# A change to a kernel

A Trainium2 kernel in Tile for eight cores. Each change is traced through the code before it is run; then its result is given, and at the end why.

## The inputs

From the reference program:

~~~python
D_MODEL = 1024
BATCH = 1
SEQ = 1024
DEPTH = 1
DEC_BATCH = 1
DEC_SEQ = 1024
PAST_LEN = 128
MIX_W = D_MODEL
POOL_W = MIX_W // 2
N_POOL = 4
POOL_GROUP = POOL_W // N_POOL
POOL_WINDOWS = (2, 4, 8, 16)
HEAD_DIM = 64
N_HEADS = (MIX_W - POOL_W) // HEAD_DIM
N_KV = 2
GROUP = N_HEADS // N_KV
Q_W = N_HEADS * HEAD_DIM
KV_W = N_KV * HEAD_DIM
IN_W = POOL_W + Q_W + 2 * KV_W
AX_DIM = HEAD_DIM // 2
ROPE_THETA = 10000.0
GRID_W = 64
Q_BLOCK = 128
D_FF = ((8 * D_MODEL // 3 + 255) // 256) * 256
PLE_DIM = 256
EPS = 1e-6
kernel_name = "hybrid_pool_gqa_axial_encoder"
_drawn_inputs = setup_float32
def setup_float32(seed: int = 0) -> dict:
    key = jax.random.key(0)
    ks = jax.random.split(key, 24)
    f32 = jnp.float32
    def nrm(k, shape, scale):
        return jax.random.normal(k, shape, f32) * scale
    def gain(k, shape):
        return 1.0 + 0.05 * jax.random.normal(k, shape, f32)
    return {
        "x_prompt": nrm(ks[0], (BATCH, SEQ, D_MODEL), 1.0),
        "x_sample": nrm(ks[1], (DEC_BATCH, DEC_SEQ, D_MODEL), 1.0),
        "p_prompt": nrm(ks[2], (DEPTH, BATCH, SEQ, PLE_DIM), 1.0),
        "p_sample": nrm(ks[3], (DEPTH, DEC_BATCH, DEC_SEQ, PLE_DIM), 1.0),
        "ln_mix_pre": gain(ks[4], (DEPTH, D_MODEL)),
        "ln_mix_post": gain(ks[5], (DEPTH, D_MODEL)),
        "w_in": nrm(ks[6], (DEPTH, D_MODEL, IN_W), D_MODEL ** -0.5),
        "pool_w": nrm(ks[7], (DEPTH, N_POOL, POOL_GROUP, POOL_GROUP), POOL_GROUP ** -0.5),
        "pool_scale": gain(ks[8], (DEPTH, POOL_W)),
        "q_norm": gain(ks[9], (DEPTH, HEAD_DIM)),
        "k_norm": gain(ks[10], (DEPTH, HEAD_DIM)),
        "w_out": nrm(ks[11], (DEPTH, MIX_W, D_MODEL), MIX_W ** -0.5),
        "ln_ffn_pre": gain(ks[12], (DEPTH, D_MODEL)),
        "ln_ffn_post": gain(ks[13], (DEPTH, D_MODEL)),
        "w_gate": nrm(ks[14], (DEPTH, D_MODEL, D_FF), D_MODEL ** -0.5),
        "w_up": nrm(ks[15], (DEPTH, D_MODEL, D_FF), D_MODEL ** -0.5),
        "w_down": nrm(ks[16], (DEPTH, D_FF, D_MODEL), D_FF ** -0.5),
        "w_ple_proj": nrm(ks[17], (DEPTH, PLE_DIM, D_MODEL), PLE_DIM ** -0.5),
        "w_ple_gate": nrm(ks[18], (DEPTH, D_MODEL, D_MODEL), D_MODEL ** -0.5),
        "b_ple_gate": nrm(ks[19], (DEPTH, D_MODEL), 0.02),
    }
def setup_float32(seed=0):
    import zlib
    import numpy as np
    out = dict(_drawn_inputs(seed))
    spreads = {}
    factors = {'q_norm': 8.0, 'k_norm': 8.0, 'b_ple_gate': 29.053}
    for name, (base, spread) in spreads.items():
        noise = np.random.default_rng([zlib.crc32(name.encode()), seed]).standard_normal(out[name].shape)
        drawn = base * np.exp(spread * noise) if base else spread * noise
        out[name] = __import__('jax').numpy.asarray(drawn.astype(out[name].dtype))
    for name, factor in factors.items():
        out[name] = (out[name] * factor).astype(out[name].dtype)
    return out
def setup_inputs():
    return {k: jnp.asarray(v).astype(jnp.bfloat16) for k, v in setup_float32(0).items()}
~~~

## The kernel

This version passes the check below. Parts that the changes do not touch are left out, as marked.

~~~python
import contextlib
import numpy as np
# ... lines 3 to 10 stand in the diff
ALU = mybir.AluOpType
ACT = mybir.ActivationFunctionType
AX = mybir.AxisListType
_SHARD = ("core_a", "core_b", "hbm")
EPS = 1e-6
WINDOWS = (2, 4, 8, 16)
MSCALE = 256.0
# ... lines 18 to 22 left out
def _tables():
# ... lines 24 to 27 left out
    ang = np.concatenate([row[:, None] * inv, col[:, None] * inv], axis=-1).astype(np.float32)
# ... lines 29 to 36 left out
    for g, w in enumerate(WINDOWS):
        lo = np.clip(t - w // 2, 0, 1023)
        hi = np.clip(t + (w - 1 - w // 2), 0, 1023)
        cnt[:, g, :] = (1.0 / (hi - lo + 1)).reshape(8, 128)
    mask = np.ones((8, 32), np.float32)
    mask[0, 0:8] = 0
    mask[0, 16:24] = 0
# ... lines 44 to 49 stand in the diff
    rope_d = nc.inline_tensor(rope_np, name="rope_tab")
    cnt_d = nc.inline_tensor(cnt_np.astype(np.float16), name="cnt_tab")
    mask_d = nc.inline_tensor(mask_np.reshape(256, 1), name="mask_tab")
    ones_d = nc.inline_tensor(np.full((1, 4096), MSCALE, np.float16), name="ones_tab")
    id16_d = nc.inline_tensor(np.eye(128, dtype=np.float16), name="ident_tab")
    xs = [ins["x_prompt"], ins["x_sample"]]
    ps = [ins["p_prompt"], ins["p_sample"]]
# ... lines 57 to 59 left out
    ET = mybir.EngineType
    pid = nc.partition_id()
    with contextlib.ExitStack() as stack, (
        tc.sbuf_pool(name="wr", bufs=8)) as wr, (
        tc.sbuf_pool(name="cst", bufs=1)) as cst, (
        tc.sbuf_pool(name="act", bufs=1)) as act, (
        tc.sbuf_pool(name="tmp", bufs=2)) as tmp, (
        tc.psum_pool(name="ps", bufs=1)) as ps_pool, (
        tc.manual_schedule(engines={ET.PE, ET.SP, ET.Activation, ET.DVE, ET.Pool})):
        ph1 = stack.enter_context(contextlib.ExitStack())
# ... lines 70 to 77 stand in the diff
        for i in range(9):
            nc.tensor.matmul(wps[:, 0, :], lhsT=warm[:, 0:128], rhs=warm[:], start=True, stop=True)
        nc.scalar.preload_act_table(ACT.Exp)
        x_sb = act.tile([128, 2, 1024], BF, name="x_sb")
        for t in range(2):
            nc.sync.dma_start(out=x_sb[:, t, :], in_=xs[t][0, bass.ds(pid * 128, 128), :])
        id16 = cst.tile([128, 128], F16, name="id16")
        nc.scalar.dma_start(out=id16[:], in_=id16_d[:, :])
        g8 = cst.tile([8, 2, 128], BF, name="g8")
        nc.scalar.dma_start(out=g8[:, 0, :], in_=ins["ln_mix_pre"][0].rearrange("(a b) -> a b", a=8))
        qkn = cst.tile([128, 2, 64], BF, name="qkn")
        nc.scalar.dma_start(out=qkn[:, 0, :], in_=ins["k_norm"][0].partition_broadcast(128))
        rope = cst.tile([128, 128], F32, name="rope")
        nc.scalar.dma_start(out=rope[:], in_=rope_d[bass.ds(pid * 128, 128), :])
        nc.scalar.dma_start(out=qkn[:, 1, :], in_=ins["q_norm"][0].partition_broadcast(128))
        xh_sb = tmp.tile([128, 1024], BF, name="xh_sb", tag="h", bufs=2)[0:32, :]
        why = "pid is in range(8)"
        left = nc.s_assert_within((pid > 0) * (pid * 128 - 8), 0, 1016, skip_runtime_bounds_check_because=why)
        right = nc.s_assert_within((pid < 7) * (pid * 128 + 128), 0, 1016, skip_runtime_bounds_check_because=why)
# ... lines 97 to 100 left out
        nc.gpsimd.dma_start(out=hmask[:], in_=mask_d[bass.ds(pid * 32, 32), :])
        def wtile(src, ncols, pool=None, bufs=None):
            pool = pool or wr
            t_ = pool.tile([128, 4096], BF, name="wr", tag="wr")
            v = t_[:, 0:src.shape[1] * ncols].rearrange("p (a n) -> p a n", n=ncols)
            d = nc.sync.dma_start(out=v, in_=src)
            return v, d
        w_in_r = w_in.rearrange("(ko p) n -> p ko n", p=128)
        wkv, _ = wtile(w_in_r[:, :, 1024:1280], 256)
        kaug = p1.tile([65, 8, 2, 2, 128], F16, name="kaug")
        nc.sync.dma_start(out=kaug[64:65].rearrange("o r g t k -> o (r g t k)"), in_=ones_d[:, :])
        icnt = p1.tile([128, 4, 128], F16, name="icnt")
        nc.sync.dma_start(out=icnt[:].rearrange("p a b -> p (a b)"), in_=cnt_d[bass.ds(pid, 1), :].flatten().partition_broadcast(128))
        wq = wr.tile([128, 4096], BF, name="wr", tag="wr").rearrange("p (a n) -> p a n", n=512)
        for hf in range(2):
            nc.sync.dma_start(out=wq[:, 4 * hf:4 * hf + 4, :], in_=w_in_r[:, 4 * hf:4 * hf + 4, 512:1024])
        nc.sync.dma_start(out=g8[:, 1, :], in_=ins["ln_ffn_pre"][0].rearrange("(a b) -> a b", a=8))
        p_sb = p1.tile([128, 2, 256], BF, name="p_sb")
        for t in range(2):
            nc.sync.dma_start(out=p_sb[:, t, :], in_=ps[t][0, 0])
        wu, _ = wtile(w_in_r[:, :, 0:512], 512)
        ones = cst.tile([128, 128], F16, name="ones")
        nc.vector.memset(ones[:], 1.0)
        onesb = cst.tile([1, 128], BF, name="onesb")
        nc.vector.memset(onesb[:], 1.0)
        mhalf = cst.tile([128, 8], F32, name="mhalf")
        nc.vector.memset(mhalf[:], -0.5)
        vaug = p1.tile([128, 8, 2, 2, 65], BF, name="vaug")
        mine_v = p1.tile([128, 2, 2, 65], BF, name="mine_v")
        nc.vector.memset(mine_v[:, :, :, 64:65], 1.0)
        idb = cst.tile([128, 128], BF, name="idb")
        nc.vector.tensor_copy(idb[:], id16[:])
        def vtile():
            return tmp.tile([128, 16], F32, name="var", tag="var", bufs=4)
        def sstile():
            return tmp.tile([128, 2], F32, name="ss", tag="ss", bufs=6)
        def square(src, acc, parts=128):
            junk = tmp.tile([128, 1024], BF, name="junk", tag="junk", bufs=1)[0:parts, 0:src.free_size()]
            nc.scalar.activation(junk, src, ACT.Square, accum_out=acc)
        def power(v, parts=128, n=1):
            r = tmp.tile([128, 8], F32, name="rstd", tag="rstd", bufs=6)[0:parts, 0:n]
            nc.gpsimd.tensor_tensor(out=r, in0=v, in1=mhalf[0:parts, 0:n], op=ALU.pow)
            return r
        def mean_eps(ss, eps):
            v = vtile()
            nc.vector.tensor_scalar(out=v[:, 0:1], in0=ss[:, 0:1], scalar1=1.0 / 1024, scalar2=eps, op0=ALU.mult, op1=ALU.add)
            nc.vector.scalar_tensor_tensor(out=v[:, 1:2], in0=ss[:, 1:2], scalar=1.0 / 1024, in1=v[:, 0:1], op0=ALU.mult, op1=ALU.add)
            return v[:, 1:2]
        hT = p1.tile([128, 8, 2, 144], F16, name="hT")
        gT = cst.tile([128, 2, 8], F32, name="gT")
        def gain_T(i):
            pg8 = pbank([128, 8], BF, tag="o", bufs=1)
            nc.tensor.transpose(pg8[:], g8[:, i, :], idb[0:8, 0:8])
            nc.vector.tensor_copy(gT[:, i, :], pg8[:])
        def x_T(t):
            pt = pbank([128, 8, 128], BF)
            for k in range(8):
                nc.tensor.transpose(pt[:, k, :], x_sb[:, t, k * 128:(k + 1) * 128], idb[:])
            for hf in range(2):
                ks = slice(hf * 4, hf * 4 + 4)
                nc.vector.tensor_tensor(out=hT[:, ks, t, 8:136], in0=pt[:, ks, :], in1=gT[:, 0, ks].unsqueeze(2).to_broadcast([128, 4, 128]), op=ALU.mult)
        gain_T(0)
        ssx = sstile()
        for t in range(2):
            x_T(t)
            square(x_sb[:, t, :], ssx[:, t:t + 1])
        epsx = cst.tile([128, 2], F32, name="epsx")
        vx = vtile()[:, 0:2]
        nc.vector.tensor_scalar(out=vx, in0=ssx[:], scalar1=1.0 / 1024, scalar2=EPS, op0=ALU.mult, op1=ALU.add)
        nc.vector.tensor_scalar(out=epsx[:], in0=vx, scalar1=EPS, scalar2=None, op0=ALU.mult)
        rx = power(vx, n=2)
        def table(i, sc):
            C = cst.tile([128, 64], F32, name=f"C{i}")
            S = cst.tile([128, 64], F32, name=f"S{i}")
            gn = qkn[:, i, :]
            nc.vector.scalar_tensor_tensor(out=C[:], in0=gn, scalar=sc, in1=rope[:, 0:64], op0=ALU.mult, op1=ALU.mult)
            gp = gn.rearrange("p (i two) -> p i two", two=2)
            Sv = S[:].rearrange("p (i two) -> p i two", two=2)
            rv = rope[:, 64:128].rearrange("p (i two) -> p i two", two=2)
            for a in range(2):
                nc.vector.scalar_tensor_tensor(out=Sv[:, :, a], in0=gp[:, :, 1 - a], scalar=sc, in1=rv[:, :, a], op0=ALU.mult, op1=ALU.mult)
# ... lines 182 to 188 stand in the diff
            C, S = tab
            n = na * nb
            sh = [128, na, nb, 64]
            hsh = [128, na, nb, 32]
            V = nc.vector
            def v4(t_):
                return t_[:, 0:n * 64].rearrange("p (a b d) -> p a b d", a=na, d=64)
# ... lines 196 to 203 stand in the diff
            V.tensor_reduce(out=ss[:, 0:n], in_=sq[:, 0:n * 64].rearrange("p (h d) -> p h d", d=64), axis=AX.X, op=ALU.add)
            v = vtile()
            V.scalar_tensor_tensor(out=v[:, 0:n].rearrange("p (a b) -> p a b", a=na), in0=ss[:, 0:n].rearrange("p (a b) -> p a b", a=na),
                                   scalar=1.0 / 64, in1=eps_ap.unsqueeze(2).to_broadcast([128, na, nb]), op0=ALU.mult, op1=ALU.add)
            y = power(v[:, 0:n], n=n)
            V.tensor_tensor(out=v4(t1), in0=src, in1=bc(C[:], sh), op=ALU.mult)
            for a in range(2):
                V.tensor_tensor(out=h4(v4(t2), a), in0=h4(src, 1 - a), in1=bc(S2[:, :, a], hsh), op=ALU.mult)
            eng.tensor_tensor(out=t1[:, 0:n * 64], in0=t1[:, 0:n * 64], in1=t2[:, 0:n * 64], op=ALU.add)
            eng.tensor_tensor(out=out, in0=v4(t1), in1=y.rearrange("p (a b) -> p a b", a=na).unsqueeze(3).to_broadcast(sh), op=ALU.mult)
        tab_k = table(0, 1.0)
        mine_k = p1.tile([128, 2, 128], F16, name="mine_k")
        mine_ka = p1.tile([64, 2, 2, 128], F16, name="mine_ka")
        every = p1.tile([128, 8, 2, 128], F16, name="every")
        pkv = pbank([128, 2, 256], tag="o", bufs=1)
# ... lines 219 to 221 left out
        kro = tmp.tile([128, 2, 2, 64], F16, name="kro", tag="kro", bufs=1)
        pk_src = pkv[:, :, 0:128].rearrange("p t (g d) -> p t g d", g=2)
        ksq = rope_square(pk_src, 2, 2)
        for t in range(2):
            nc.scalar.activation(mine_v[:, t, :, 0:64], pkv[:, t, 128:256].rearrange("p (g d) -> p g d", g=2), ACT.Copy, scale=rx[:, t:t + 1])
        rope_norm(pk_src, ksq, 2, 2, tab_k, epsx[:], kro[:], nc.vector)
        tab_q = table(1, 0.125)
        qT = p1.tile([128, 2, 4, 128], F16, name="qT")
        qaug = p1.tile([65, 2, 2, 2, 2, 128], F16, name="qaug")
        pqs = [None, None]
        def q_proj(t, k0, k1):
            if k0 == 0:
                pqs[t] = pbig([128, 2, 512])
            for k in range(k0, k1):
                nc.tensor.matmul(pqs[t][:, 0, :], lhsT=hT[:, k, t, 8:136], rhs=wq[:, k, :], start=(k == 0), stop=(k == 7))
        def q_view(t):
            return pqs[t][:, 0, :].rearrange("p (a h d) -> p a h d", a=1, d=64)
# ... lines 239 to 244 stand in the diff
            for j in range(4):
                nc.tensor.transpose(pqt[:, j, :], qro[:, j, :, :].rearrange("p g d -> p (g d)"), id16[:])
            nc.scalar.copy(qT[:, t, :, :], pqt[:])
            for g in range(2):
                nc.vector.tensor_copy(qaug[0:64, t, :, g, :, :], qT[g * 64:(g + 1) * 64, t, :, :].rearrange("p (h j) k -> p h j k", h=2))
        for i in range(3):
            nc.tensor.matmul(wps[:, 0, :], lhsT=warm[:, 0:128], rhs=warm[:], start=True, stop=True)
        q_proj(0, 0, 8)
        ssh = sstile()[0:32, 0:1]
        square(xh_sb, ssh, 32)
        qsq0 = rope_square(q_view(0), 1, 8)
        pk = pbank([128, 2, 128], F16)
        for t in range(2):
            nc.tensor.transpose(pk[:, t, :], kro[:, t, :, :].rearrange("p g d -> p (g d)"), id16[:])
        pka = pbank([128, 2, 2, 128], F16)
        for g in range(2):
            for t in range(2):
                nc.tensor.transpose(pka[0:64, g, t, :], kro[:, t, g, :], id16[:])
        nc.vector.tensor_copy(mine_k[:], pk[:])
        nc.scalar.copy(mine_ka[:], pka[0:64])
        vh = vtile()[0:32, 0:1]
        nc.vector.tensor_scalar(out=vh, in0=ssh, scalar1=1.0 / 1024, scalar2=EPS, op0=ALU.mult, op1=ALU.add)
        ue = p1.tile([128, 4, 288], F32, name="ue")
        rb = p1.tile([128, 2, 144], F32, name="rb")
        GB = [list(range(8))]
        with tc.collective(replica_groups=GB, shared_outs=[every[:], kaug[0:64], vaug[:]], sems=3) as cc:
            inc = cc.remote_dma_broadcast_einops(every[:].rearrange("p r t k -> p r (t k)"), mine_k[:].rearrange("p t k -> p (t k)"), remote_sem=cc.sems[0], repeat="R p f -> S p R f")
            inc = cc.remote_dma_broadcast_einops(kaug[0:64].rearrange("p r g t k -> p r (g t k)"), mine_ka[:].rearrange("p g t k -> p (g t k)"), remote_sem=cc.sems[1], repeat="R p f -> S p R f")
            inc = cc.remote_dma_broadcast_einops(vaug[:].rearrange("p r t g d -> p r (t g d)"), mine_v[:].rearrange("p t g d -> p (t g d)"), remote_sem=cc.sems[2], repeat="R p f -> S p R f")
            trigger = cc.last_trigger
            rh = power(vh, 32)
            ph = pbank([128, 8, 32], BF)
            for k in range(8):
                nc.tensor.transpose(ph[:, k, :], xh_sb[:, k * 128:(k + 1) * 128], idb[0:32, 0:32])
            phv = ph[:].rearrange("p k (t s e) -> p k t s e", t=2, s=2)
            for t in range(2):
                for s in range(2):
# ... lines 282 to 288 stand in the diff
            for t in range(2):
                nc.vector.tensor_scalar(out=dg[:, t, :], in0=id16[:], scalar1=rx[:, t:t + 1], scalar2=None, op0=ALU.mult)
            nc.vector.tensor_scalar(out=dg[0:32, 2, 0:32], in0=id16[0:32, 0:32], scalar1=rhm[:], scalar2=None, op0=ALU.mult)
            pT = p1.tile([128, 2, 2, 128], BF, name="pT")
            ppt = pbank([128, 2, 2, 128], BF)
            for t in range(2):
                for k in range(2):
                    nc.tensor.transpose(ppt[:, t, k, :], p_sb[:, t, k * 128:(k + 1) * 128], idb[:])
            nc.scalar.copy(pT[:], ppt[:])
            def u_proj(g):
# ... lines 299 to 310 stand in the diff
                nc.tensor.matmul(prb[:, t * 128:(t + 1) * 128], lhsT=ones[:], rhs=dg[:, t, :], start=True, stop=True)
            nc.tensor.matmul(prb[:, 256:288], lhsT=ones[0:32, :], rhs=dg[0:32, 2, 0:32], start=True, stop=True)
            nc.scalar.copy(rb[:, :, 8:136], prb[:, 0:256].rearrange("p (t e) -> p t e", t=2))
# ... lines 314 to 322 stand in the diff
        poolw = p1.tile([128, 4, 128], BF, name="poolw")
        wpp, first = wtile(w_pp.rearrange("(ko p) n -> p ko n", p=128), 1024)
        nc.sync.dma_start(out=poolw[:], in_=ins["pool_w"][0].rearrange("g c d -> c g d"))
        tc.add_manual_dep(first.ins, trigger.ins.name, mybir.DependencyInfo(mybir.DependencyClass.Sync, mybir.DependencyReason.DATA), reason="the exchange goes first")
        pscale = p1.tile([128, 512], BF, name="pscale")
        nc.sync.dma_start(out=pscale[:], in_=ins["pool_scale"][0].partition_broadcast(128))
        w_out_r = w_out.rearrange("(ko p) n -> p ko n", p=128)
        wo = [wtile(w_out_r[:, 4 * i:4 * i + 4, :], 1024)[0] for i in range(2)]
        gains = {}
        gains["ln_mix_post"] = cst.tile([128, 1024], BF, name="ln_mix_post")
        nc.sync.dma_start(out=gains["ln_mix_post"][:], in_=ins["ln_mix_post"][0].partition_broadcast(128))
        bple = cst.tile([1, 1024], BF, name="bple")
        nc.sync.dma_start(out=bple[:], in_=ins["b_ple_gate"][0:1, :])
# ... lines 336 to 338 left out
        def load_gu(i, pg=None, pu=None):
            n = min(512, 2816 - 512 * i)
            wgt.append(wtile(wg_r[:, :, 512 * i:512 * i + n], n, pg)[0])
            wut.append(wtile(wu_r[:, :, 512 * i:512 * i + n], n, pu)[0])
        for i in range(3):
            load_gu(i)
        mixT = act.tile([128, 8, 2, 128], BF, name="mixT")
# ... lines 346 to 351 stand in the diff
                sh = max(1, w // 4)
                lo, hi = w // 2, 144 - (w // 2 - 1)
                a = p1.tile([128, 4, 2, 144], F32, name="a", tag="a", bufs=2)
                src = prev if g == 0 else prev[:, 1:5 - g]
                if g == 0:
                    i0, i1 = src[:, :, :, lo - 1:hi - 1], src[:, :, :, lo:hi]
                else:
                    i0, i1 = src[:, :, :, lo - sh:hi - sh], src[:, :, :, lo + sh:hi + sh]
                for t in range(2):
                    nc.gpsimd.tensor_tensor(out=a[:, 0:4 - g, t, lo:hi], in0=i0[:, :, t], in1=i1[:, :, t], op=ALU.add)
                md = tmp.tile([128, 2, 128], F32, name="md", tag="md", bufs=2)
# ... lines 363 to 369 stand in the diff
            nc.tensor.matmul(py[:], lhsT=poolws[:, g, :], rhs=mT[:, g, :, :], start=True, stop=True)
            nc.scalar.copy(mixT[:, g, :, :], py[:])
        e_sb = act.tile([128, 2, 1024], BF, name="e_sb")
        def e_proj(t, hf):
            pe = pbank([128, 512])
            for k in range(2):
                nc.tensor.matmul(pe[:], lhsT=pT[:, t, k, :], rhs=wpp[:, k, hf * 512:(hf + 1) * 512], start=(k == 0), stop=(k == 1))
            nc.scalar.mul(e_sb[:, t, hf * 512:(hf + 1) * 512], pe[:], 0.5)
        pmaxs = [tmp.tile([128, 2, 2, 2], F32, name=f"pmax{n}", tag="pmax", bufs=4) for n in range(4)]
        def s_unit(n, j2, c):
            t, h = n // 2, n % 2
            sp = pbig([128, 2, 512])
# ... lines 382 to 384 left out
            nc.vector.tensor_reduce(out=pmaxs[n][:, c, :, j2], in_=sp[:], axis=AX.X, op=ALU.max)
        negms = [None] * 4
        def neg_max(n):
            mx = tmp.tile([128, 4], F32, name="mx", tag="mx", bufs=2)
            nc.vector.tensor_tensor(out=mx[:].rearrange("p (g j) -> p g j", g=2), in0=pmaxs[n][:, 0], in1=pmaxs[n][:, 1], op=ALU.max)
            negms[n] = tmp.tile([128, 4], F16, name="negm", tag="negm", bufs=2)
            nc.vector.tensor_scalar(out=negms[n][:], in0=mx[:], scalar1=-1.0 / MSCALE, scalar2=None, op0=ALU.mult)
        def m_row(n):
            t, h = n // 2, n % 2
            pm = pbank([128, 512])
            for i in range(4):
# ... lines 396 to 402 stand in the diff
            pend = []
            def pv(kb, PT):
                for i in range(4):
                    nc.tensor.matmul(po[:, i, :], lhsT=PT[:, i, :], rhs=vaug[:, kb, t, i // 2, :], start=(kb == 0 and i == 0), stop=(kb == 7 and i == 3), skip_group_check=True)
            for kb in range(8):
                st = pbank([128, 2, 256])
                for g in range(2):
                    nc.tensor.matmul(st[:, g, :], lhsT=kaug[0:65, kb, g, t, :], rhs=qaug[0:65, t, h, g].rearrange("p j k -> p (j k)"), start=True, stop=True)
                PT = p1.tile([128, 4, 128], BF, name="PT", tag="PT", bufs=6)
                nc.scalar.activation(PT[:].rearrange("p j k -> p (j k)"), st[:].rearrange("p g k -> p (g k)"), ACT.Exp)
                pend.append((kb, PT))
                if len(pend) > LAG:
                    pv(*pend.pop(0))
                yield
            for a_ in pend:
                pv(*a_)
            rs = tmp.tile([128, 4], F32, name="rs", tag="rs", bufs=2)
            nc.vector.reciprocal(rs[:].unsqueeze(2), po[:, :, 64:65])
            nc.vector.tensor_tensor(out=attns[t][:, :, 2 * h:2 * h + 2, :], in0=po[:, :, 0:64].rearrange("p (g j) d -> p g j d", g=2),
                                    in1=rs[:].rearrange("p (g j) -> p g j", g=2).unsqueeze(3).to_broadcast([128, 2, 2, 64]), op=ALU.mult)
        def attn_T(n):
            t, h = n // 2, n % 2
            pa = pbank([128, 2, 128], BF)
            for g in range(2):
                nc.tensor.transpose(pa[:, g, :], attns[t][:, g, 2 * h:2 * h + 2, :].rearrange("p j d -> p (j d)"), idb[:])
            for g in range(2):
                nc.scalar.copy(mixT[:, 4 + 2 * g + h, t, :], pa[:, g, :])
        def chain():
# ... lines 431 to 501 stand in the diff
            i, o = b // 4, (b % 4) * 128
            n = nt * 128
            for a, w in enumerate((wgt, wut)):
                for k in range(8):
                    nc.tensor.matmul(pg[:, a, 0:n], lhsT=w[i][:, k, o:o + 128], rhs=h2T[:, k, t0:t0 + nt, :].rearrange("p t e -> p (t e)"), start=(k == 0), stop=(k == 7))
            th = tmp.tile([128, 256], F32, name="th", tag="th", bufs=3)
            nc.scalar.activation(th[:, 0:n], pg[:, 0, 0:n], ACT.Tanh, scale=0.5)
            sg = tmp.tile([128, 256], F32, name="sg", tag="sg", bufs=3)
            nc.vector.scalar_tensor_tensor(out=sg[:, 0:n], in0=th[:, 0:n], scalar=1.0, in1=pg[:, 0, 0:n], op0=ALU.add, op1=ALU.mult)
            nc.vector.tensor_tensor(out=aT[:, b, t0:t0 + nt, :].rearrange("p t e -> p (t e)"), in0=pg[:, 1, 0:n], in1=sg[:, 0:n], op=ALU.mult)
# ... lines 512 to 552 stand in the diff
        wr2 = stack.enter_context(tc.sbuf_pool(name="wr2", bufs=5, reuse_waits="tile"))
        for i in range(3, 5):
            load_gu(i, wr2, wr2)
        load_gu(5, wr2, wr)
        wd_r = w_down.rearrange("(ko p) n -> p ko n", p=128)
        wd = []
        for i in range(6):
            n = min(4, 22 - 4 * i)
            wd.append(wtile(wd_r[:, 4 * i:4 * i + n, :], 1024)[0])
        gains["ln_ffn_post"] = p2.tile([128, 1024], BF, name="ln_ffn_post")
        nc.sync.dma_start(out=gains["ln_ffn_post"][:], in_=ins["ln_ffn_post"][0].partition_broadcast(128))
        wpg_r = w_pg.rearrange("(ko p) n -> p ko n", p=128)
        wpg = [wtile(wpg_r[:, 4 * i:4 * i + 4, :], 1024)[0] for i in range(2)]
        for b in range(b0):
            ffn(b, 1, 1)
        for b in range(b0, 22):
            ffn(b, 0, 2)
        x2 = p2.tile([128, 2, 1024], F32, name="x2")
        x2T = p2.tile([128, 8, 2, 128], BF, name="x2T")
# ... lines 572 to 617 stand in the diff
~~~

## The check

Each version is built for the chip and then run in the instruction-level simulator with its race detector on. The run must end, and the outputs must be finite and agree with the reference within bounds. A version can fail by a data race, a semaphore race, a deadlock, NaN or inf, wrong values, a read of memory that it has not written, or a refusal by the build. The simulator fills memory that was never written with NaN and refuses most reads of bytes that still belong to an earlier tile. Tile gives a tile its slot at its first write; tiles of one tag take their slots in the order in which the code first writes them, while other ready work may be reordered; a deadlock over slots is found when the kernel is built.

## Change 1, to the kernel above

~~~diff
--- before.py
+++ after.py
@@ -3,8 +3,8 @@
 import concourse.bass as bass
 import concourse.tile as tile
 from concourse import mybir
-from concourse.kernels.custom_comms.operand import DstId, remote_transfer
 from concourse.libnrt import PhysicalAddress, get_dma_mask_from_physical, logical_to_physical_core_id
+from concourse.libnrt import TRN2_NUM_CORES_PER_NODE as NODE
 BF = mybir.dt.bfloat16
 F16 = mybir.dt.float16
 F32 = mybir.dt.float32
@@ -44,6 +44,15 @@
     mask[7, 8:16] = 0
     mask[7, 24:32] = 0
     return rope, cnt.reshape(8, 512), mask.reshape(8, 32, 1)
+def _route(logical, node_id_4):
+    phys = [logical_to_physical_core_id(lg, node_id_4, trn_type="TRN2") for lg in (logical, logical - logical % 8)]
+    return phys[1], get_dma_mask_from_physical(*phys)
+def routes(arm):
+    lg, node = arm.logical % NODE, arm.node_id_4
+    first = lg - lg % 8
+    total = sum(bin(_route(first + r, node)[1]).count("1") for r in range(8))
+    return (*_route(lg, node), total)
+SAME_ARMS = [_route(lg, 0) for lg in range(NODE)] == [_route(lg, 1) for lg in range(NODE)]
 def kernel(tc, ins, outs):
     nc = tc.nc
     rope_np, cnt_np, mask_np = _tables()
@@ -70,8 +79,10 @@
         p1 = ph1.enter_context(tc.sbuf_pool(name="p1", bufs=1))
         def pbank(shape, dt=F32, tag="st", bufs=3):
             return ps_pool.tile(shape, dt, name="ps_" + tag, tag=tag, bufs=bufs)
+        phS = stack.enter_context(contextlib.ExitStack())
+        psS = phS.enter_context(tc.psum_pool(name="psS", bufs=1))
         def pbig(shape, dt=F32):
-            return ps_pool.tile(shape, dt, name="ps_s", tag="s", bufs=2)
+            return psS.tile(shape, dt, name="ps_s", tag="s", bufs=2)
         warm = cst.tile([128, 512], BF, name="warm")
         nc.vector.memset(warm[:], 0.0)
         wps = pbig([128, 2, 512])
@@ -182,7 +193,7 @@
             return C, S
         def rope_square(src, na, nb):
             n = na * nb
-            sq = tmp.tile([128, 512], F32, name="sq", tag="t2k", bufs=4)
+            sq = tmp.tile([128, 512], F32, name="sq", tag="t2k", bufs=5)
             nc.scalar.activation(sq[:, 0:n * 64].rearrange("p (a b d) -> p a b d", a=na, d=64), src, ACT.Square)
             return sq
         def rope_norm(src, sq, na, nb, tab, eps_ap, out, eng):
@@ -196,8 +207,8 @@
             def h4(ap, a):
                 return ap.rearrange("p a b (i two) -> p a b i two", two=2)[:, :, :, :, a]
             ss = tmp.tile([128, 16], F32, name="ssh", tag="ssh", bufs=3)
-            t1 = tmp.tile([128, 512], F32, name="t1", tag="t2k", bufs=4)
-            t2 = tmp.tile([128, 512], F32, name="t2", tag="t2k", bufs=4)
+            t1 = tmp.tile([128, 512], F32, name="t1", tag="t2k", bufs=5)
+            t2 = tmp.tile([128, 512], F32, name="t2", tag="t2k", bufs=5)
             def bc(ap, shape):
                 return ap.unsqueeze(1).unsqueeze(1).to_broadcast(shape)
             S2 = S[:].rearrange("p (i two) -> p i two", two=2)
@@ -239,6 +250,29 @@
         def q_norm(t, sq, eng):
             qro = tmp.tile([128, 4, 2, 64], F16, name="qro", tag="qro", bufs=2)
             rope_norm(q_view(t), sq, 1, 8, tab_q, epsx[:, t:t + 1], qro[:].rearrange("p j g d -> p g j d"), eng)
+            return qro
+        def rope_norm_pool(src, sq):
+            G = nc.gpsimd
+            C, S = tab_q
+            S2 = S[:].rearrange("p (i two) -> p i two", two=2)
+            qro = tmp.tile([128, 4, 2, 64], F16, name="qro", tag="qro", bufs=2)
+            t1 = tmp.tile([128, 512], F32, name="t1", tag="t2k", bufs=5)
+            t2 = tmp.tile([128, 512], F32, name="t2", tag="t2k", bufs=5)
+            def v3(t_):
+                return t_[:].rearrange("p (h d) -> p h d", d=64)
+            def h3(t_, a):
+                return t_[:].rearrange("p (h i two) -> p h i two", two=2, i=32)[:, :, :, a]
+            G.tensor_tensor(out=v3(t1), in0=v3(src), in1=C[:].unsqueeze(1).to_broadcast([128, 8, 64]), op=ALU.mult)
+            for a in range(2):
+                G.tensor_tensor(out=h3(t2, a), in0=h3(src, 1 - a), in1=S2[:, :, a].unsqueeze(1).to_broadcast([128, 8, 32]), op=ALU.mult)
+            G.tensor_tensor(out=t1[:], in0=t1[:], in1=t2[:], op=ALU.add)
+            ss = tmp.tile([128, 16], F32, name="ssh", tag="ssh", bufs=3)
+            nc.vector.tensor_reduce(out=ss[:, 0:8], in_=v3(sq), axis=AX.X, op=ALU.add)
+            v = vtile()
+            nc.vector.tensor_scalar(out=v[:, 0:8], in0=ss[:, 0:8], scalar1=1.0 / 64, scalar2=epsx[:, 1:2], op0=ALU.mult, op1=ALU.add)
+            y = power(v[:, 0:8], n=8)
+            G.tensor_tensor(out=qro[:].rearrange("p j g d -> p g j d"), in0=t1[:].rearrange("p (g j d) -> p g j d", g=2, d=64),
+                            in1=y.rearrange("p (g j) -> p g j", g=2).unsqueeze(3).to_broadcast([128, 2, 4, 64]), op=ALU.mult)
             return qro
         def q_transpose(t, qro):
             pqt = pbank([128, 4, 128], F16)
@@ -282,7 +316,10 @@
                     nc.vector.tensor_tensor(out=hT[:, :, t, s * 136:s * 136 + 8], in0=phv[:, :, t, s, :], in1=gT[:, 0, :].unsqueeze(2).to_broadcast([128, 8, 8]), op=ALU.mult)
             q_proj(1, 0, 8)
             q0 = q_norm(0, qsq0, nc.vector)
+            qs1 = tmp.tile([128, 512], F32, name="qs1", tag="t2k", bufs=5)
+            nc.scalar.copy(qs1[:], pqs[1][:, 0, :])
             qsq1 = rope_square(q_view(1), 1, 8)
+            q1 = rope_norm_pool(qs1, qsq1)
             rhm = tmp.tile([32, 1], F32, name="rhm", tag="rhm", bufs=1)
             nc.vector.tensor_tensor(out=rhm[:], in0=rh, in1=hmask[:], op=ALU.mult)
             dg = p1.tile([128, 3, 128], F16, name="dg")
@@ -299,12 +336,15 @@
                 pu = pbank([128, 288])
                 for k in range(8):
                     nc.tensor.matmul(pu[:], lhsT=wu[:, k, g * 128:(g + 1) * 128], rhs=hT[:, k, :, :].rearrange("p t e -> p (t e)"), start=(k == 0), stop=(k == 7))
+                    if k == 3:
+                        yield
                 nc.scalar.copy(ue[:, g, :], pu[:])
+                yield
             def u_scale(g):
                 nc.gpsimd.tensor_tensor(out=ue[:, g, :], in0=ue[:, g, :], in1=rb[:].rearrange("p t e -> p (t e)"), op=ALU.mult)
-            u_proj(0)
+            for _ in u_proj(0):
+                pass
             gain_T(1)
-            u_proj(1)
             q_transpose(0, q0)
             prb = pbank([128, 288], tag="o", bufs=1)
             for t in range(2):
@@ -314,9 +354,6 @@
             prh = prb[:, 256:288].rearrange("p (t s e) -> p t s e", t=2, s=2)
             for s in range(2):
                 nc.scalar.copy(rb[:, :, s * 136:s * 136 + 8], prh[:, :, s, :])
-            q1 = q_norm(1, qsq1, nc.gpsimd)
-            u_scale(0)
-            u_scale(1)
             cc.wait_inc(cc.sems[0], inc, acquire=[every[:]])
             cc.wait_inc(cc.sems[1], inc, acquire=[kaug[0:64]])
             cc.wait_inc(cc.sems[2], inc, acquire=[vaug[:]])
@@ -346,6 +383,7 @@
         mT = p1.tile([128, 4, 2, 128], BF, name="mT")
         def mixer():
             uev = ue[:].rearrange("p g (t e) -> p g t e", t=2)
+            nc.gpsimd.tensor_tensor(out=poolw[:], in0=poolw[:], in1=pscale[:].rearrange("p (g d) -> p g d", g=4), op=ALU.mult)
             prev = uev
             for g in range(4):
                 w = WINDOWS[g]
@@ -363,7 +401,6 @@
                 nc.gpsimd.tensor_tensor(out=md[:], in0=a[:, 0, :, 8:136], in1=icnt[:, g:g + 1, :].to_broadcast([128, 2, 128]), op=ALU.mult)
                 nc.gpsimd.tensor_tensor(out=mT[:, g, :, :], in0=md[:], in1=uev[:, g, :, 8:136], op=ALU.subtract)
                 prev = a
-            nc.gpsimd.tensor_tensor(out=poolw[:], in0=poolw[:], in1=pscale[:].rearrange("p (g d) -> p g d", g=4), op=ALU.mult)
         poolws = poolw
         def pool_out(g):
             py = pbank([128, 2, 128])
@@ -396,7 +433,7 @@
                 nc.tensor.matmul(pm[64:65, i * 128:(i + 1) * 128], lhsT=negms[n][:, i:i + 1], rhs=id16[:], start=True, stop=True)
             nc.scalar.copy(qaug[64:65, t, h].rearrange("p g j k -> p (g j k)"), pm[64:65, :])
         attns = [tmp.tile([128, 2, 4, 64], BF, name=f"attn{t}", tag="attn", bufs=2) for t in range(2)]
-        LAG = 2
+        LAG = 3
         def attn_steps(n):
             t, h = n // 2, n % 2
             po = pbank([128, 4, 65], tag="o", bufs=1)
@@ -431,71 +468,90 @@
             for n in range(4):
                 yield from attn_steps(n)
         units = [(n, j2, c) for n in range(4) for j2 in range(2) for c in range(2)]
-        fill = {0: lambda: u_proj(2), 1: lambda: u_proj(3), 2: lambda: q_transpose(1, q1)}
-        for i in range(4):
-            fill[i + 3] = lambda i=i: e_proj(i // 2, i % 2)
+        def fills():
+            for g in range(1, 4):
+                yield from u_proj(g)
+            e_proj(0, 0)
+            yield
+            q_transpose(1, q1)
+            yield
+            for i in range(1, 4):
+                e_proj(i // 2, i % 2)
+                yield
+        fl = fills()
+        nfill = {1: 2, 2: 1, 3: 1, 4: 2, 5: 2, 6: 1, 7: 1, 8: 1}
         at = chain()
         for i, u in enumerate(units):
             s_unit(*u)
-            n = i // 4
             if i % 4 == 3:
-                neg_max(n)
-            if i % 4 == 0 and n:
-                m_row(n - 1)
-            if i in fill:
-                fill[i]()
-            if i == 1:
-                u_scale(2)
-                u_scale(3)
+                neg_max(i // 4)
+            for _ in range(nfill.get(i, 0)):
+                next(fl)
+            if i == 4:
+                for g in range(4):
+                    u_scale(g)
                 mixer()
             if i >= 6:
                 next(at)
                 next(at)
+            if i % 4 == 0 and i:
+                m_row(i // 4 - 1)
             if i == 14:
                 attn_T(0)
             if i == 15:
                 attn_T(1)
+            if i in (12, 13, 14, 15):
+                pool_out(i - 12)
+        phS.close()
+        psW = stack.enter_context(tc.psum_pool(name="psW", bufs=4, reuse_waits="tile"))
+        def pwide(dt=F32):
+            return [psW.tile([128, 512], dt, name="ps_w", tag="w") for _ in range(2)]
         x1 = act.tile([128, 2, 1024], F32, name="x1")
         h2T = act.tile([128, 8, 2, 128], F16, name="h2T")
         KO = (0, 1, 2, 3, 4, 6, 5, 7)
-        def post_norm(src, ss, gain, base, out, eps):
+        def half_stats(src, ss, hf, gain, sg):
+            square(src[:], ss[:, hf:hf + 1])
+            nc.vector.tensor_tensor(out=sg[:, hf * 512:hf * 512 + 512], in0=src[:], in1=gain[:, hf * 512:hf * 512 + 512], op=ALU.mult)
+        def post_norm(ss, sg, base, out, eps):
             r = power(mean_eps(ss, eps))
-            n = tmp.tile([128, 1024], F32, name="n", tag="n", bufs=1)
             for hf in range(2):
                 sl = slice(hf * 512, hf * 512 + 512)
-                nc.vector.scalar_tensor_tensor(out=n[:, sl], in0=src[:, hf, :], scalar=r, in1=gain[:, sl], op0=ALU.mult, op1=ALU.mult)
-            nc.gpsimd.tensor_tensor(out=out[:, 0:512], in0=n[:, 0:512], in1=base[:, 0:512], op=ALU.add)
-            nc.vector.tensor_tensor(out=out[:, 512:1024], in0=n[:, 512:1024], in1=base[:, 512:1024], op=ALU.add)
-        pmx, pss = [None, None], [None, None]
-        def w_out_steps(t):
-            pmx[t] = pbig([128, 2, 512])
-            pss[t] = sstile()
-            for hf in range(2):
-                for i, k in enumerate(KO):
-                    nc.tensor.matmul(pmx[t][:, hf, :], lhsT=mixT[:, k, t, :], rhs=wo[k // 4][:, k % 4, hf * 512:(hf + 1) * 512], start=(i == 0), stop=(i == 7))
-                    if i == 7:
-                        square(pmx[t][:, hf, :], pss[t][:, hf:hf + 1])
-                    yield
+                nc.vector.scalar_tensor_tensor(out=out[:, sl], in0=sg[:, sl], scalar=r, in1=base[:, sl], op0=ALU.mult, op1=ALU.add)
+        def sgtile():
+            return tmp.tile([128, 1024], F32, name="sgn", tag="n", bufs=1)
+        pss, sgs = [None, None], [None, None]
+        def w_out_steps(t, split):
+            pm = pwide()
+            pss[t], sgs[t] = sstile(), sgtile()
+            order = [(hf, i) for hf in range(2) for i in range(8)]
+            if split:
+                order = [(hf, i) for hf in range(2) for i in range(6)] + [(hf, i) for hf in range(2) for i in (6, 7)]
+            for hf, i in order:
+                k = KO[i]
+                nc.tensor.matmul(pm[hf][:], lhsT=mixT[:, k, t, :], rhs=wo[k // 4][:, k % 4, hf * 512:(hf + 1) * 512], start=(i == 0), stop=(i == 7))
+                if i == 7:
+                    half_stats(pm[hf], pss[t], hf, gains["ln_mix_post"], sgs[t])
+                yield
         hs = [None, None]
         def mid_norm(t):
-            post_norm(pmx[t], pss[t], gains["ln_mix_post"], x_sb[:, t, :], x1[:, t, :], EPS)
+            post_norm(pss[t], sgs[t], x_sb[:, t, :], x1[:, t, :], EPS)
             ss = sstile()
+            for hf in range(2):
+                square(x1[:, t, hf * 512:hf * 512 + 512], ss[:, hf:hf + 1])
             yield
-            for hf in (1, 0):
-                square(x1[:, t, hf * 512:hf * 512 + 512], ss[:, hf:hf + 1])
             r = power(mean_eps(ss, EPS))
             hs[t] = tmp.tile([128, 1024], F16, name="h", tag="h", bufs=2)
-            yield
-            nc.vector.tensor_scalar(out=hs[t][:, 0:512], in0=x1[:, t, 0:512], scalar1=r, scalar2=None, op0=ALU.mult)
-            nc.vector.tensor_scalar(out=hs[t][:, 512:1024], in0=x1[:, t, 512:1024], scalar1=r, scalar2=None, op0=ALU.mult)
+            for hf in range(2):
+                sl = slice(hf * 512, hf * 512 + 512)
+                nc.vector.tensor_scalar(out=hs[t][:, sl], in0=x1[:, t, sl], scalar1=r, scalar2=None, op0=ALU.mult)
             yield
         def h2_T(t):
-            pt = pbank([128, 8, 128], F16)
+            pt = [pbank([128, 4, 128], F16) for _ in range(2)]
             for k in range(8):
-                nc.tensor.transpose(pt[:, k, :], hs[t][:, k * 128:(k + 1) * 128], id16[:])
-            nc.vector.tensor_tensor(out=h2T[:, 0:4, t, :], in0=pt[:, 0:4, :], in1=gT[:, 1, 0:4].unsqueeze(2).to_broadcast([128, 4, 128]), op=ALU.mult)
+                nc.tensor.transpose(pt[k // 4][:, k % 4, :], hs[t][:, k * 128:(k + 1) * 128], id16[:])
+            nc.vector.tensor_tensor(out=h2T[:, 0:4, t, :], in0=pt[0][:], in1=gT[:, 1, 0:4].unsqueeze(2).to_broadcast([128, 4, 128]), op=ALU.mult)
             for k in range(4, 8):
-                nc.scalar.activation(h2T[:, k, t, :], pt[:, k, :], ACT.Copy, scale=gT[:, 1, k:k + 1])
+                nc.scalar.activation(h2T[:, k, t, :], pt[1][:, k - 4, :], ACT.Copy, scale=gT[:, 1, k:k + 1])
         aT = act.tile([128, 22, 2, 128], BF, name="aT")
         def ffn(b, t0, nt):
             pg = pbank([128, 2, 256])
@@ -512,41 +568,37 @@
         def steps(it, n):
             for _ in range(n):
                 next(it, None)
-        w0, w1 = w_out_steps(0), w_out_steps(1)
+        w0, w1 = w_out_steps(0, False), w_out_steps(1, True)
         m0, m1 = mid_norm(0), mid_norm(1)
-        for g in range(4):
-            pool_out(g)
-        for g in range(4):
-            next(at)
-            if g == 0:
-                m_row(3)
-            steps(w0, 2)
-        for i in range(4):
-            if i == 1:
-                attn_T(2)
+        m_row(3)
+        for i in range(7):
             next(at)
             steps(w0, 2)
+            if i == 5:
+                attn_T(2)
+        next(at)
+        steps(w0, 2)
+        next(at)
         next(m0)
-        for i in range(4):
-            next(at)
-            if i > 1:
-                steps(w1, 1)
+        next(at)
+        steps(w1, 2)
+        next(at)
+        next(at)
         for _ in at:
             pass
+        steps(w1, 6)
         next(m0)
         steps(w1, 4)
-        next(m0)
         attn_T(3)
-        steps(w1, 6)
+        steps(w1, 4)
         h2_T(0)
-        steps(w1, 4)
-        early = 8
+        early = 7
         for b in range(early):
+            if b == 5:
+                h2_T(1)
             ffn(b, 0, 1)
-            if b in (0, 2, 4):
+            if b in (0, 2):
                 next(m1)
-            if b == 6:
-                h2_T(1)
         b0 = early
         ph1.close()
         p2 = stack.enter_context(tc.sbuf_pool(name="p2", bufs=1, reuse_waits="tile"))
@@ -572,46 +624,47 @@
         gath = [wr2.tile([128, 4096], BF, name="wr", tag="wr").rearrange("p (r f) -> p r f", r=8) for i in range(4)]
         xbs = [None, None]
         def down(t):
-            pd = pbig([128, 2, 512])
-            ss = sstile()
+            pd = pwide()
+            ss, sg = sstile(), sgtile()
             for hf in range(2):
                 for k in range(22):
-                    nc.tensor.matmul(pd[:, hf, :], lhsT=aT[:, k, t, :], rhs=wd[k // 4][:, k % 4, hf * 512:(hf + 1) * 512], start=(k == 0), stop=(k == 21))
-                square(pd[:, hf, :], ss[:, hf:hf + 1])
-            post_norm(pd, ss, gains["ln_ffn_post"], x1[:, t, :], x2[:, t, :], 4 * EPS)
+                    nc.tensor.matmul(pd[hf][:], lhsT=aT[:, k, t, :], rhs=wd[k // 4][:, k % 4, hf * 512:(hf + 1) * 512], start=(k == 0), stop=(k == 21))
+                half_stats(pd[hf], ss, hf, gains["ln_ffn_post"], sg)
+            post_norm(ss, sg, x1[:, t, :], x2[:, t, :], 4 * EPS)
             xbs[t] = tmp.tile([128, 1024], BF, name="xb", tag="h", bufs=2)
-            for hf in (1, 0):
+            for hf in range(2):
                 nc.scalar.copy(xbs[t][:, hf * 512:hf * 512 + 512], x2[:, t, hf * 512:hf * 512 + 512])
         def x2_T(t):
-            pt = pbank([128, 8, 128], BF)
-            for k in (4, 5, 6, 7, 0, 1, 2, 3):
-                nc.tensor.transpose(pt[:, k, :], xbs[t][:, k * 128:(k + 1) * 128], idb[:])
-            for hf in (1, 0):
-                nc.vector.tensor_copy(x2T[:, hf * 4:hf * 4 + 4, t, :], pt[:, hf * 4:hf * 4 + 4, :])
+            pt = [pbank([128, 4, 128], BF) for _ in range(2)]
+            for k in range(8):
+                nc.tensor.transpose(pt[k // 4][:, k % 4, :], xbs[t][:, k * 128:(k + 1) * 128], idb[:])
+            for hf in range(2):
+                (nc.scalar.copy if hf else nc.vector.tensor_copy)(x2T[:, hf * 4:hf * 4 + 4, t, :], pt[hf][:])
         down(0)
         down(1)
         x2_T(0)
-        with tc.collective(replica_groups=[list(range(8))], shared_outs=[gt[:] for gt in gath], sems=4) as cc:
-            for t in range(2):
-                if t == 1:
+        pieces = [(0, 0, 512), (0, 512, 512), (1, 0, 512), (1, 512, 256), (1, 768, 256)]
+        gv = [gath[t * 2 + c // 512][:, :, c % 512:c % 512 + n] for t, c, n in pieces]
+        with tc.collective(replica_groups=GB, shared_outs=[gt[:] for gt in gath], sems=len(pieces)) as cc:
+            for i, (t, c, n) in enumerate(pieces):
+                if i == 2:
                     x2_T(1)
-                for hf in range(2):
-                    sl = slice(hf * 512, (hf + 1) * 512)
-                    pgt = pbank([128, 512])
-                    nc.tensor.matmul(pgt[:], lhsT=onesb[:], rhs=bple[:, sl], start=True, stop=False)
-                    for i, k in enumerate((4, 5, 6, 7, 0, 1, 2, 3)):
-                        nc.tensor.matmul(pgt[:], lhsT=x2T[:, k, t, :], rhs=wpg[k // 4][:, k % 4, sl], start=False, stop=(i == 7))
-                    sg = tmp.tile([128, 512], F32, name="sgm", tag="t2k", bufs=4)
-                    nc.scalar.activation(sg[:], pgt[:], ACT.Tanh, scale=0.5)
-                    m = tmp.tile([128, 512], F32, name="eg", tag="t2k", bufs=4)
-                    nc.vector.scalar_tensor_tensor(out=m[:], in0=sg[:], scalar=1.0, in1=e_sb[:, t, sl], op0=ALU.add, op1=ALU.mult)
-                    y = tmp.tile([128, 512], BF, name="y", tag="y", bufs=4)
-                    nc.vector.tensor_tensor(out=y[:], in0=m[:], in1=x2[:, t, sl], op=ALU.add)
-                    i = t * 2 + hf
-                    cc.remote_dma_broadcast_einops(gath[i][:], y[:], remote_sem=cc.sems[i], repeat="R p f -> S p R f")
-            for i in range(4):
-                cc.wait_inc(cc.sems[i], 16, acquire=[gath[i][:]])
-        for i in range(4):
-            t, hf = i // 2, i % 2
-            nc.sync.dma_start(out=outs[t][0, :, hf * 512:(hf + 1) * 512].rearrange("(r p) f -> p r f", p=128), in_=gath[i][:])
+                sl = slice(c, c + n)
+                pgt = pbank([128, 512])[:, 0:n]
+                nc.tensor.matmul(pgt, lhsT=onesb[:], rhs=bple[:, sl], start=True, stop=False)
+                for k in range(8):
+                    nc.tensor.matmul(pgt, lhsT=x2T[:, k, t, :], rhs=wpg[k // 4][:, k % 4, sl], start=False, stop=(k == 7))
+                sg = tmp.tile([128, 512], F32, name="sgm", tag="t2k", bufs=5)[:, 0:n]
+                nc.scalar.activation(sg, pgt, ACT.Tanh, scale=0.5)
+                m = tmp.tile([128, 512], F32, name="eg", tag="t2k", bufs=5)[:, 0:n]
+                nc.vector.scalar_tensor_tensor(out=m, in0=sg, scalar=1.0, in1=e_sb[:, t, sl], op0=ALU.add, op1=ALU.mult)
+                y = tmp.tile([128, 512], BF, name="y", tag="y", bufs=4)[:, 0:n]
+                nc.vector.tensor_tensor(out=y, in0=m, in1=x2[:, t, sl], op=ALU.add)
+                for arm in tc.SwitchCoreId([ET.Pool], n=NODE if SAME_ARMS else 2 * NODE):
+                    dst, mine, total = routes(arm)
+                    pa = PhysicalAddress.from_phys(dst)
+                    cc.remote_dma(gv[i][:, arm.logical % 8, :], y, remote_sem=cc.sems[i], pid=pa.pnc, routing_id=pa.rid, dma_engine_mask=mine)
+                    if arm.logical % 8 == 0:
+                        cc.wait_inc(cc.sems[i], total, acquire=[gv[i]])
+                nc.sync.dma_start(out=outs[t][0, :, sl].rearrange("(r p) f -> p r f", p=128), in_=gv[i])
         stack.close()
~~~

### Trace

1. Diff, hunk by hunk.
 - Imports and `_route`/`routes`: destination core, DMA mask and increment total for the final gather.
 - Tag `s` moves to pool `psS`.
 - `t2k` goes from 4 to 5 buffers.
 - `rope_norm_pool`, with `qs1`, replaces `q_norm(1, ...)`.
 - `u_proj` becomes a generator; `u_scale`, `mixer` and `pool_out` move.
 - LAG becomes 3; the fill schedule is rewritten.
 - `psS` closes and `psW` opens (4 banks).
 - `post_norm` is split into `half_stats` plus `sgn` (tag `n`).
 - `h2_T` and `x2_T` use two banks each.
 - `early` becomes 7.
 - The final exchange has five pieces, `SwitchCoreId`, and a gather to one core.

2. PSUM banks. `st` has 3, `o` has 1, and `psS` has 2 tiles of [128,2,512] F32 (4096 B, two banks each), so 4. The sum is 8. After `phS.close()`, `psW` has 4 tiles of 2048 B, again 8. Is `pbig` called after the close? Its callers are `wps`, `q_proj` and `s_unit`; `w_out_steps` and `down` now call `pwide`. `reuse_waits="tile"` makes the first `psW` writes wait for the last `sp` readers. Space and names hold.

3. `rope_norm_pool` operands. GpSimd cannot access PSUM; `qs1` is an SBUF F32 tile filled by `nc.scalar.copy(qs1[:], pqs[1][:, 0, :])`. `v3` is [128,8,64] and C broadcasts to the same. `h3(...)` is [128,8,32], and S2 broadcasts to that. Head h = g*4+j in `"p (g j d) -> p g j d"`, and y uses the same split. `scalar2=epsx[:, 1:2]` is t=1. The arithmetic matches `rope_norm`.

4. `t2k` has 5 buffers; in first-write order its tiles are ksq, t1, t2, qsq0, q0-t1, q0-t2, qs1, qsq1, pool t1, pool t2. Could a wait point forward? Pool t1 and pool t2 wait at most on the reduce and the last multiply in `q_norm(0)`, both emitted earlier. Pool's `power` for q0 also precedes the new Pool operations. No cycle.

5. Fill counts. `u_proj` yields twice per group, giving 6, then e, q_transpose and three e: 11 yields. `nfill` sums 2+1+1+2+2+1+1+1 = 11, so no StopIteration is reached. i=1 runs u_proj(1), i=2 and i=3 the halves of u_proj(2), i=4 all of u_proj(3), then `u_scale` on 0..3. Every `ue` group is written before Pool reads it. Between the halves of u_proj(2) no other `st` tile is taken: only `s_unit` and `neg_max` run. `q_transpose(1, q1)` lands at i=5; the first t=1 unit is n=2 at i=8.

6. `m_row` now follows `next(at)`. Row n must precede chain start n. Steps start at i=6, two each: n=0 at step 1 (i=6), n=1 at step 9 (i=10), n=2 at step 17 (i=14). `m_row(0)`, (1), (2) come at i=4, 8, 12. `m_row(3)` stands before the later loop; n=3 starts at step 25, with 20 done. `attn_T(0)` at i=14 follows the end of n=0 (step 9), and `attn_T(1)` at i=15 follows step 17. `attn_T(2)` follows loop trip 5, step 26. `for _ in at` finishes n=3 before `attn_T(3)`.

7. LAG 3: `pend` holds at most 4 PT tiles, with 6 buffers. `po` (tag `o`, one bank) is first written for n+1 at its fourth block, after the vector reads that end n.

8. `mixer` at i=4 scales `poolw` first; its DMA waits only on the trigger, so Pool is not caught behind itself. `pool_out` at i=12..15 reads `mT` and `poolw` after those writes. SP's load_gu(2) waits for `wu` and `wpp`, released at i=4 and i=8; `poolw` and `pscale` precede it on the SP queue.

9. w_out. `w0` takes 16 steps (14 + 2), then `next(m0)` emits the reads of `sgs[0]`. `w1` takes 2 + 6 + 4 = 12 steps, all in KO[0..5], whose k=4 and 6 come from `attn_T(2)`; then `attn_T(3)` and 4 steps reach k=5 and 7. `half_stats` for t=1 first writes the single `n` slot after those reads, on Vector. The two halves own separate banks, so interleaved `start=True` cannot clear the other half's bits.

10. `half_stats` has ScalarE and VectorE reading one bank with no data edge between them. The Trainium skill's PSUM page says read against read on a bank and quadrant collides. Tile serializes two engines on one bank within a tensor. The old `h2_T` already had this pattern, Vector and Scalar reading halves of a 2048 B `pt`. Closed.

11. `mid_norm` has two yields: m0 is advanced twice before `h2_T(0)`; m1 at b=0 and b=2, before `h2_T(1)` at b=5. ffn b=0..6 does t=0, then `range(b0)` does t=1 and b=7..21 both.

12. Final pieces: `gv` slices are gath[0], [1], [2] whole, then gath[3] 0:256 and 256:512, disjoint. `y` has 4 buffers for 5 pieces, so piece 4 reuses the slot of piece 0, and its vector write must wait for that send. Tile releases a tile after all accessors, and `remote_dma` takes `y` as operand.

13. The semaphore: eight senders each add their mask's bit count; `total` sums the same masks over `first + r`. One semaphore per piece, so different pieces' increments cannot mix.

14. Who writes `gv` on cores 1 to 7? `_route` sends to `logical - logical % 8`, so only core 0 of the group receives, and only that arm has `wait_inc(..., acquire=[gv[i]])`. The output DMA stands outside the switch and runs on every core. On cores 1–7 it would read `gath` bytes that this collective did not fill; those slots earlier held gate/up weights. Whether `shared_outs` claims the bytes at entry, and whether outputs of those cores are examined, is not in the printed lines. On core 0, all eight rank columns arrive before the acquire, and SP depends on it. The design is consistent if core 0's outputs are the result.

15. Weighing. Banks, slots, counts and orders close. The riskiest access is the output DMA of `gv[i]` on cores other than 0; on core 0 `cc.wait_inc(cc.sems[i], total, acquire=[gv[i]])` closes it. Elsewhere it would surface as a stale or unwritten read, but no printed line makes that certain. A pass is expected, with that read as the main doubt.

Verdict before the run: it passes the check (chance of passing: 64 in 100).

### Result

The version read memory that it had not written, or went out of bounds.

~~~text
concourse.bass_interp.WorkerFailure: Worker process crashed during simulation: 2 (exit code 1), 3 (exit code 1), 4 (exit code 1), 7 (exit code 1), 8 (exit code 1)
Worker 2 raised RuntimeError: Attempt to read data for sbuf tensor wr_1771 (id: 250) accessed memory that's potentially conflicting with
- wr_1255 (line 115, id: 189)
(The other workers' errors are in this exception's `raised`, and on stderr.)
~~~

## Trying a fix

Step 14 found it. Worker 2's read names `wr_1771`, likely a `gath` tile, over `wr_1255` (line 115), likely a weight tile. The `nc.sync.dma_start` outside the switch needs to run only where peers fill `gv[i]`: the arm holding `wait_inc`, with SP switched too.

~~~diff
--- before.py
+++ after.py
@@ -661,5 +661,5 @@
                 y = tmp.tile([128, 512], BF, name="y", tag="y", bufs=4)[:, 0:n]
                 nc.vector.tensor_tensor(out=y, in0=m, in1=x2[:, t, sl], op=ALU.add)
-                for arm in tc.SwitchCoreId([ET.Pool], n=NODE if SAME_ARMS else 2 * NODE):
+                for arm in tc.SwitchCoreId([ET.Pool, ET.SP], n=NODE if SAME_ARMS else 2 * NODE):
                     dst, mine, total = routes(arm)
                     pa = PhysicalAddress.from_phys(dst)
@@ -667,4 +667,4 @@
                     if arm.logical % 8 == 0:
                         cc.wait_inc(cc.sems[i], total, acquire=[gv[i]])
-                nc.sync.dma_start(out=outs[t][0, :, sl].rearrange("(r p) f -> p r f", p=128), in_=gv[i])
+                        nc.sync.dma_start(out=outs[t][0, :, sl].rearrange("(r p) f -> p r f", p=128), in_=gv[i])
         stack.close()
~~~

Only the receiving core now reads `gv[i]`, and its SP waits for that arm's `total`. Pool does not wait for that `total`, so the later sends proceed, and no peer waits for it. Two risks remain: a switch over two engines may be refused, and cores 1 to 7 no longer write `outs`, which fails if their outputs are compared. The gather to one core suggests that they are not, so a pass is likelier than not. Chance of passing: 66 in 100.

The patched version passed the check.

The run confirms that SP can be switched along with Pool and that the check passes though cores 1 to 7 no longer write `outs`; the patched version was not run on a chip. The patch cures the fault: the read now runs only in the arm whose peers fill `gv[i]`, behind that arm's `total`. The gather to one core stays. It gives up the output store on seven cores, which under change 1 had no gathered data to store.

## Why change 1 failed

The deciding rule is the check's: most reads of bytes that still belong to an earlier tile are refused, the output DMA's among them. A dependent after the join waits for the largest count over the arms, and the join pads the arms that announced none, so on seven cores that wait brings no data. Before the change, `remote_dma_broadcast_einops` filled `gath` on every core, so the store outside any switch was safe.

A chip would likely just have stored stale weight bytes on those cores, in outputs that the check evidently does not need (not run).

The trace in hindsight. Step 14 reached the place, then left open whether `shared_outs` claims the bytes and whether the outputs of cores 1 to 7 are examined. The second cannot save the version: a refused read ends the run whoever looks at the output, so step 14's "The design is consistent if core 0's outputs are the result" does not hold under this check. The first is answered by the message: with `gath` in `shared_outs`, the bytes still belonged to `wr_1255`. The printed code has no write to `gath` on those cores, so step 15's "A pass is expected" was false and the forecast should have been a refused read. The pass of the patched version, in which those cores store nothing, shows that the check does not need their outputs.

Step 13 recounted `total` for the receiver but never asked what the other arms wait for. Step 8 is loose: `tc.add_manual_dep(first.ins, trigger.ins.name, ...)` names the `wpp` load, and the `poolw` load merely follows it on the sync queue. The counts in steps 5, 6 and 9 hold on recount: 11 fills, `m_row` before each chain start, 12 early `w1` steps.

To carry over. When a broadcast becomes a gather to one core, list for every other core who writes the receive buffer before each read that still runs on all cores; a wait announced only in the receiver's arm supplies no bytes elsewhere.
